# A change to a kernel

A Trainium2 kernel in raw Bass. Each change is traced through the code before it is run; then its result is given, and at the end why.

## The inputs

From the reference program:

~~~python
D_MODEL = 1024
BATCH = 1
SEQ = 256
DEPTH = 2
GRID_W = 64
CTX_LEN = 256
NORM_EPS = 1e-6
ROPE_THETA = 10000.0
Q_BLOCK = 128
GDN_HEADS = 8
GDN_DK = 64
GDN_DV = 64
GDN_CONV = 5
GDN_CHUNK = 64
GDN_QK_W = GDN_HEADS * GDN_DK
GDN_V_W = GDN_HEADS * GDN_DV
MLA_HEADS = 8
MLA_NOPE = 64
MLA_ROPE = 32
MLA_V = 64
MLA_Q_LORA = 256
MLA_KV_LORA = 128
NA_HEADS = 8
NA_DIM = 64
NA_WIN_H = 8
NA_WIN_W = 16
NA_W = NA_HEADS * NA_DIM
GQA_HEADS = 8
GQA_KV_HEADS = 2
GQA_DIM = 64
D_FF = -(-(8 * D_MODEL) // (3 * 256)) * 256
EVEN_SPLITS = (2 * GDN_QK_W + GDN_V_W, GDN_V_W, 2 * GDN_HEADS, 2 * GDN_HEADS, MLA_Q_LORA, MLA_KV_LORA, MLA_ROPE)
ODD_SPLITS = (NA_W, NA_W, NA_W, GQA_HEADS * GQA_DIM, GQA_KV_HEADS * GQA_DIM, GQA_KV_HEADS * GQA_DIM)
IN_EVEN = sum(EVEN_SPLITS)
IN_ODD = sum(ODD_SPLITS)
MIX_EVEN = GDN_V_W + MLA_HEADS * MLA_V
MIX_ODD = NA_W + GQA_HEADS * GQA_DIM
N_EVEN = (DEPTH + 1) // 2
N_ODD = DEPTH // 2
HEAD_DIM = 64
ATTN_WIDTH = D_MODEL // 2
KV_HEADS = 2
def setup_inputs(seed=0):
    out = dict(first_inputs(seed))
    for name, value in second_inputs(seed + 1).items():
        if name != "x":
            out[name + "_2"] = value
    return out
def setup_inputs(seed=0):
    import zlib
    import numpy as np
    out = dict(_drawn_inputs(seed))
    spreads = {}
    factors = {'mla_q_norm': 4.703,
     'mla_kv_norm': 2.98,
     'na_rpb': 12.351,
     'gqa_q_norm': 4.458,
     'gqa_k_norm': 4.477,
     'conv_ln_b_2': 4.665,
     'gdn_out_norm': 2.921}
    for name, (base, spread) in spreads.items():
        noise = np.random.default_rng([zlib.crc32(name.encode()), seed]).standard_normal(out[name].shape)
        drawn = base * np.exp(spread * noise) if base else spread * noise
        out[name] = jnp.asarray(drawn.astype(out[name].dtype))
    for name, factor in factors.items():
        out[name] = (out[name] * factor).astype(out[name].dtype)
    return out
~~~

## The kernel

This version passes the check below. Parts that the changes do not touch are left out, as marked.

~~~python
from contextlib import ExitStack
from dataclasses import dataclass
import concourse.bass as bass
from concourse import mybir
import numpy as np
F32 = mybir.dt.float32
I32 = mybir.dt.int32
ALU = mybir.AluOpType
ACT = mybir.ActivationFunctionType
AX = mybir.AxisListType.X
P = 128
D = 1024
KT = D // P
S = 256
T2 = 2 * S
GRID = 64
FF = 2816
# ... lines 18 to 23 left out
CB = 16
# ... lines 25 to 28 left out
SPARSE_ATTENTION = 7168
def columns(width, start=0):
    return [list(range(start + P * i, start + P * (i + 1))) for i in range(width // P)]
# ... lines 32 to 38 left out
def pack_tiles(w, tiles, rows=None):
    rows = np.arange(w.shape[0]) if rows is None else rows
    out = []
    for t in tiles:
        t = np.array(t)
        b = np.zeros((len(rows), P), np.float32)
        b[:, t >= 0] = w[rows][:, t[t >= 0]]
        out.append(b.reshape(-1, P, P))
    return np.concatenate(out)
def pack_rows(w, tiles):
    b = pack_tiles(w, tiles)
    n = len(tiles)
    return np.ascontiguousarray(b.reshape(n, -1, P, P).transpose(1, 0, 2, 3)).reshape(-1, P, P)
# ... lines 52 to 57 left out
def weight_blocks(x):
# ... lines 59 to 68 left out
    out.append(np.zeros((-sum(len(a) for a in out) % CB, P, P), np.float32))
    out.append(mods[5])
# ... lines 71 to 82 stand in the diff
        out.append((in_quarters, interleaved)[i](pack_tiles(x["w_ffn_gate"][i], columns(FF)), pack_tiles(x["w_ffn_up"][i], columns(FF)), KT))
        out.append(np.zeros((-sum(len(a) for a in out) % CB, P, P), np.float32))
# ... lines 85 to 175 left out
    at, out = 0, {}
# ... lines 177 to 205 left out
    def __init__(self, sem):
        self.sem, self.n = sem, 0
    def reserve(self, k):
        b = self.n
        self.n += k
        return b
def need(eng, deps):
    for sig, count in deps:
        if count > 0:
            eng.wait_ge(sig.sem, count)
class Plan:
    ENGINES = ("sync", "gpsimd", "scalar", "vector", "tensor")
    def __init__(self, nc, ctx, const_at, vector_at, n_blocks):
# ... lines 219 to 226 left out
        self.psum = ctx.enter_context(nc.psum_tensor("banks", [P, 8, 512], F32))
# ... lines 228 to 230 left out
        self.last_use = {}
        self.steps = {"vector": self.counter("vector_order"), "scalar": self.counter("scalar_order"), "gpsimd": self.counter("gpsimd_order")}
    def sbuf(self, name, n, dt=F32):
        return self.ctx.enter_context(self.nc.sbuf_tensor(name, [P, n], dt))[:, :]
    def counter(self, name):
        if name not in self.counters:
            self.counters[name] = Counter(self.ctx.enter_context(self.nc.semaphore(name)))
        return self.counters[name]
    def c(self, name):
        at, n = self.const_at[name]
        return self.const[:, at:at + n]
    def v(self, name):
        at, n = self.vector_at[name]
        return self.vec[:, at:at + n]
    def bank(self, n, width=512):
        return self.psum[:, n, 0:width]
    def next_blocks(self, n, done):
        first = self.taken
        self.taken += n
# ... lines 250 to 255 stand in the diff
        c = i // CB
        if c > self.seen_chunk:
            pe.wait_ge(self.chunk_arrived[c % RING].sem, 16 * (c // RING + 1))
            self.seen_chunk = c
    def add(self, **programs):
        self.programs.append(programs)
# ... lines 262 to 269 left out
def matmul_stage(K, n_m, n_k, rhs, T, evac, deps, who=None, k_ready=None, rows=None, banks=(0, 1, 2, 3), squares=False):
    who = who or (lambda m: "scalar")
    made, out = K.counter("products"), {e: K.counter(f"taken_out_by_{e}") for e in ("scalar", "vector")}
    b = made.reserve(n_m)
    after = []
# ... lines 275 to 277 left out
    first = [K.next_blocks(n_k, (made, b + m + 1)) for m in range(n_m)]
# ... lines 279 to 317 left out
    K.add(tensor=tensor, scalar=taker("scalar"), vector=sum_squares if squares else taker("vector"))
# ... lines 319 to 324 left out
def token_stage(K, n_k, width, lhs, n_t, evac, deps, banks=(0, 1, 2, 3)):
    made, out = K.counter("products"), K.counter("taken_out_by_scalar")
    b, e = made.reserve(1), out.reserve(n_t)
    n = -(-width // P)
    first = K.next_blocks(n_k * n, (made, b + 1))
    def tensor(pe):
        need(pe, deps)
        for k in range(n_k):
            K.arrived(pe, first + k * n)
            for t in range(n_t):
                mm = pe.matmul(K.bank(banks[t], width), lhs(k, t), K.block(first + k * n, n)[:, 0:width], start=(k == 0), stop=(k == n_k - 1))
        mm.then_inc(made.sem, 1)
    def scalar(act):
        act.wait_ge(made.sem, b + 1)
        for t in range(n_t):
            evac(act, t, K.bank(banks[t], width)).then_inc(out.sem, 1)
    K.add(tensor=tensor, scalar=scalar)
    return [(out, e + n_t)]
def scale_stage(K, groups, T, lhs, scale, apply, deps, eps="eps", n_apply=None, src_ready=None, sums=None):
# ... lines 344 to 352 left out
        for g, tiles in enumerate(groups):
# ... lines 354 to 370 left out
        for g, tiles in enumerate(groups):
# ... lines 372 to 384 left out
    K.add(scalar=scalar, tensor=tensor, vector=vector)
    return applied, ap, [(applied, ap + (n_apply or len(groups)))]
def token_norm(K, sums, T, apply, deps):
# ... lines 388 to 390 left out
    total, root, inverse = K.psum[:, 4, 0:nt], K.token_root[:, 0:nt], K.token_inverse[:, 0:nt]
    def scalar(act):
        act.wait_ge(summed.sem, su + 1)
        act.activation(root, total, ACT.Sqrt, bias=K.c("eps"), scale=1.0 / D).then_inc(rooted.sem, 1)
    def tensor(pe):
        need(pe, deps)
        for t in range(nt):
            mm = pe.matmul(total[:, t:t + 1], sums[:, t * P:t * P + P], K.c("ones")[:, 0:1], start=True, stop=True)
        mm.then_inc(summed.sem, 1)
        pe.wait_ge(inverted.sem, iv + 1)
        for t in range(nt):
            mm = pe.matmul(K.bank(5)[:, t * P:t * P + P], inverse[:, t:t + 1].to_broadcast([P, P]), K.c("ident"), start=True, stop=True)
        mm.then_inc(spread.sem, 1)
    def vector(dve):
        dve.wait_ge(rooted.sem, ro + 1)
        dve.reciprocal(inverse, root).then_inc(inverted.sem, 1)
        dve.wait_ge(spread.sem, sp + 1)
        apply(dve, 0, K.bank(5, T), lambda ins: ins.then_inc(applied.sem, 1))
    K.add(scalar=scalar, tensor=tensor, vector=vector)
# ... lines 410 to 416 stand in the diff
    def apply(dve, g, r, emit):
        for k in range(KT):
            for hf in halves:
                o = hf * S - lo
# ... lines 421 to 426 stand in the diff
        for k in range(KT):
            act.wait_ge(applied.sem, ap + k + 1)
            for hf in halves:
                o = hf * S - lo
                ins = act.activation(out[:, k, o:o + S], out[:, k, o:o + S], ACT.Identity, bias=shift(k, hf))
            ins.then_inc(shifted.sem, 1)
    K.add(scalar=scalar)
    return (lambda k: [(shifted, b + k + 1)]), [(shifted, b + KT)]
def residual(K, h, T, lo, y, gain, deps):
# ... lines 436 to 448 left out
    applied, ap, ready = token_norm(K, K.sums[:, 0:T], T, apply, deps)
    return ready, lambda k: [(applied, ap + k + 1)]
class Modulation:
    def __init__(self, K, layer, n, silu, mod, product_bank, turned_bank, row=None):
        self.K, self.layer, self.n, self.silu, self.mod = K, layer, n, silu, mod
        self.banks = product_bank, turned_bank
        self.sig = [K.counter(x) for x in ("mod_product", "mod_kept", "mod_turned", "mod_added")]
        self.at = [x.reserve(1 if i else KT) for i, x in enumerate(self.sig)]
        self.first = [K.next_blocks(16, (self.sig[0], self.at[0] + k + 1)) for k in range(KT)]
        self.row = K.root[:, self.at[1] % 2, :] if row is None else row
    def after(self, i):
        return [(self.sig[i], self.at[i] + (1 if i else KT))]
    def product(self, pe, lo=0, hi=KT):
# ... lines 462 to 479 left out
    def add(self, dve):
        need(dve, self.after(2))
        bias = self.K.v("b_mod").rearrange("p (l n j m) -> p l n j m", l=2, n=3, j=4)[:, self.layer, self.n]
        two = self.K.bank(self.banks[1]).rearrange("p (m j c x) -> p j m c x", m=4, j=4, c=2)[:, :, :, :, 0]
        out = self.mod[:, self.layer, 16 * self.n:16 * self.n + 16, :].rearrange("p (j m) c -> p j m c", j=4)
        dve.tensor_tensor(out=out, in0=two, in1=bc(bias, 3, 2), op=ALU.add).then_inc(self.sig[3].sem, 1)
def first_norm(K, h, piece, gains, gain, shift, out, tokens_ready, rest_of_constants):
    counts = {"squared": KT, "summed": 1, "rooted": 1, "row_inverses": 1, "n_unit": KT, "n_gains": 1, "n_by_scalar": KT // 2, "n_by_vector": KT // 2}
    sg = {n: K.counter(n) for n in counts}
    at = {n: sg[n].reserve(c) for n, c in counts.items()}
    r = K.inverse[:, 0, :]
    halves = lambda k: [(out[:, k, hf * S:hf * S + S], gain(k, hf), shift(k, hf)) for hf in range(2)]
    def tensor(pe):
        piece.product(pe, 0, 4)
        for k in range(KT):
            pe.wait_ge(sg["squared"].sem, at["squared"] + k + 1)
            mm = pe.matmul(K.bank(5), K.c("ones"), out[:, k, :], start=(k == 0), stop=(k == KT - 1))
        mm.then_inc(sg["summed"].sem, 1)
        piece.product(pe, 4, KT)
        piece.turn(pe)
# ... lines 500 to 504 left out
        act.activation(r, K.bank(5), ACT.Sqrt, bias=K.c("eps"), scale=1.0 / D).then_inc(sg["rooted"].sem, 1)
# ... lines 506 to 528 left out
    K.add(tensor=tensor, scalar=scalar, vector=vector)
# ... lines 530 to 536 left out
    K.add(vector=vector)
# ... lines 538 to 546 left out
def attention_stage(K, rounds, outs, deps, buf, beside=None):
# ... lines 548 to 550 left out
    sg = {x: K.counter(x) for x in names}
    at = {x: sg[x].reserve(c) for x, c in names.items()}
# ... lines 553 to 556 left out
    maximum, total, inverse = small[:, 0:4], small[:, 4:8], small[:, 8:12]
# ... lines 558 to 561 left out
        nk = rounds[r].n // P
        eng.wait_ge(sg["turned"].sem, at["turned"] + i + 1)
        if r >= 2:
            eng.wait_ge(sg["weighed"].sem, at["weighed"] + r - 1)
        o, ps = probT[:, i % 4, 0:nk, :], K.bank(4 + j, rounds[r].n).rearrange("p (k n) -> p k n", k=nk)
        ins = eng.tensor_copy(o, ps) if by[i] else eng.activation(o, ps, ACT.Copy)
# ... lines 568 to 592 left out
                mm.then_inc(sg["turned"].sem, 1)
# ... lines 594 to 625 left out
                act.wait_ge(sg["turned"].sem, at["turned"] + i - 3)
# ... lines 627 to 640 left out
    def vector(dve):
        for r in range(len(rounds) + 2):
# ... lines 643 to 656 left out
            if r >= 5 and (r - 2) % 4 == 3:
# ... lines 658 to 661 left out
                ps, iv = (a.rearrange("p (a n) -> p a n", a=o.shape[1]) for a in (K.bank(6), spread))
                dve.tensor_tensor(out=o, in0=ps, in1=iv, op=ALU.mult).then_inc(sg["group_out"].sem, 1)
    K.add(tensor=tensor, scalar=scalar, vector=vector)
    return [(sg["group_out"], at["group_out"] + len(outs))]
def rope_stage(K, items, rot, T, deps, tmp):
    turned, done = K.counter("rotated"), K.counter("roped")
    n = len(items)
    b, e = turned.reserve(n), done.reserve(n)
    def tensor(pe):
        need(pe, deps)
        for i, (x, lo, hi, *_) in enumerate(items):
            if i >= 2:
                pe.wait_ge(done.sem, e + i - 1)
            pe.matmul(K.psum[lo:hi, 4 + i % 2, 0:T], rot[lo:hi, lo:hi], x, start=True, stop=True).then_inc(turned.sem, 1)
    def vector(dve):
        step = K.in_turn(dve, "vector")
        need(dve, deps)
        for i, (x, lo, hi, cos, sin, out) in enumerate(items):
            dve.wait_ge(turned.sem, b + i + 1)
# ... lines 681 to 683 left out
            ins.then_inc(done.sem, 1)
            if i < n - 1:
                dve.wait_ge(done.sem, e + i + 1)
    K.add(tensor=tensor, vector=vector)
    return [(done, e + n)]
class TokenProjection:
# ... lines 690 to 702 stand in the diff
        self.at = {c: self.sg[c].reserve(x) for c, x in counts.items()}
        self.begin = K.taken
# ... lines 705 to 711 left out
    def hit(self, name, i):
        return (self.sg[name], self.at[name] + i)
# ... lines 714 to 717 left out
    def add_weights(self, dve, p, name="vector"):
        K, sg = self.K, self.sg
# ... lines 720 to 733 left out
        lo, hi = self.groups[g]
# ... lines 735 to 745 left out
        K, n = self.K, self.n
# ... lines 747 to 760 left out
        return pe.matmul(self.bank[i], left, b, start=(p == 0), stop=(p == n - 1))
    def pairs(self, pe, lo, hi, banks_free=None):
# ... lines 763 to 772 left out
            mm.then_inc(self.sg["f_products"].sem, 1)
# ... lines 774 to 778 left out
            self.product(pe, n - 1, i).then_inc(self.sg["f_products"].sem, 1)
    def turn(self, pe, tiles):
        scaled = {2: ("taken_out_by_vector", 1), 3: ("taken_out_by_vector", 2), 0: ("taken_out_by_vector", 3), 1: ("taken_out_by_scalar", 1)}
        for half in (1, 0):
            for k in tiles:
# ... lines 784 to 786 left out
                if not half:
                    mm.then_inc(self.sg["turned"].sem, 1)
    def norm(self, act):
        sg, y = self.sg, self.y
        sums, partial, root, inverse = self.K.token_sum, self.K.token_partial, self.K.token_root[:, 0:2], self.K.token_inverse[:, 0:2]
        need(act, [self.final(1)])
        act.activation(y[:, 0], self.bank[1], ACT.Copy).then_inc(sg["f_first"].sem, 1)
        for j, q in enumerate((0, 3, 2, 1)):
# ... lines 795 to 797 left out
            act.activation(self.junk[:, j % 2], y[:, q], ACT.Square, accum_out=sums[:, q:q + 1]).then_inc(sg["squared"].sem, 1)
            if j >= 2:
                half = 3 - j
                need(act, [self.hit("summed", 1)])
                need(act, [self.hit("squared", j + 1)])
                act.activation(root[:, half:half + 1], sums[:, q:q + 1], ACT.Sqrt, bias=partial[:, half:half + 1], scale=1.0 / D).then_inc(sg["rooted"].sem, 1)
        need(act, [self.hit("row_inverses", 2)])
# ... lines 805 to 811 stand in the diff
        need(dve, [self.final(6)])
        step(add(1, 0, 6))
        add(0, 0, 2).then_inc(sg["f_quarters"].sem, 1)
# ... lines 815 to 818 left out
        add(3, 2, 5).then_inc(sg["f_quarters"].sem, 1)
        need(dve, [self.final(4)])
        add(2, 2, 4).then_inc(sg["f_quarters"].sem, 1)
        need(dve, [self.hit("squared", 2)])
# ... lines 823 to 828 stand in the diff
            dve.reciprocal(iv, root[:, half:half + 1]).then_inc(sg["row_inverses"].sem, 1)
            need(dve, [self.hit("row_inverses", 2 - half)])
            for q in (2, 3) if half else (0,):
                dve.tensor_scalar(y[:, q], y[:, q], iv, None, ALU.mult).then_inc(sg["taken_out_by_vector"].sem, 1)
    def residual(self, dve, h, gain, tiles):
        lo = self.half * S
        for k in tiles:
            need(dve, [self.hit("turned", k // 2 * 2 + 2)])
            x = h[:, k, lo:lo + S]
            dve.scalar_tensor_tensor(out=x, in0=self.tile(k), scalar=gain(k, self.half), in1=x, op0=ALU.mult, op1=ALU.add).then_inc(self.sg["applied"].sem, 1)
    def run(self, h, gain, banks_free):
        self.reserve_tail()
        def tensor(pe):
            self.pairs(pe, 0, self.n - 2, {3: banks_free})
            self.last(pe)
            self.turn(pe, range(KT))
        def vector(dve):
# ... lines 846 to 851 stand in the diff
        return self.done()
    def done(self):
# ... lines 854 to 859 stand in the diff
        self.K, self.wide, self.u = K, wide, R.u.rearrange("p (k n) -> p k n", k=KT)
        z = quarters.rearrange("p i n -> p (i n)")
        m = Area(R.m)
        first, second = ([m.get(4, P) for _ in range(3)] for _ in range(2))
        rest = Area(R.u)
        later = [[rest.get(hi - lo, P) for _ in range(3)] for lo, hi in self.GROUPS[1:]]
        third = [m.get(4, P), m.get(4, P), z[:, 0:512].rearrange("p (i n) -> p i n", n=P)]
# ... lines 867 to 880 stand in the diff
        sg = {c: K.counter(c) for c in counts}
        at = {c: sg[c].reserve(x) for c, x in counts.items()}
        b.reserve_tail()
        hit = lambda name, i: (sg[name], at[name] + i)
# ... lines 885 to 891 stand in the diff
                if i:
                    need(pe, [a.hit("applied", 2 * i)])
                a.turn(pe, range(2 * i, 2 * i + 2))
                b.pairs(pe, 2 + i, 3 + i)
            for k in range(KT):
                need(pe, [hit("squared", k + 1)])
                mm = pe.matmul(K.bank(3, S), K.c("ones"), self.squares[:, k], start=(k == 0), stop=(k == KT - 1))
# ... lines 899 to 904 stand in the diff
            need(act, [a.hit("applied", KT)])
            for k in range(KT):
                act.activation(self.squares[:, k], h[:, k, 0:S], ACT.Square).then_inc(sg["squared"].sem, 1)
            need(act, [hit("summed", 1)])
            act.activation(root, K.bank(3, S), ACT.Sqrt, bias=K.c("eps"), scale=1.0 / D).then_inc(sg["rooted"].sem, 1)
            for k in range(KT):
                need(act, [hit("applied", k + 1)])
                act.activation(u[:, k, 0:S], u[:, k, 0:S], ACT.Identity, bias=next_shift(k, 0)).then_inc(sg["shifted"].sem, 1)
            b.norm(act)
        def vector(dve):
# ... lines 915 to 920 left out
                if p in (4, 6, 8):
                    b.add_tokens(dve, p // 2 - 2)
# ... lines 923 to 931 stand in the diff
            for k in range(KT):
                dve.scalar_tensor_tensor(out=u[:, k, 0:S], in0=h[:, k, 0:S], scalar=next_gain(k, 0), in1=inverse, op0=ALU.mult, op1=ALU.mult).then_inc(sg["applied"].sem, 1)
# ... lines 934 to 939 stand in the diff
def feed_forward(K, u, T, n_f, hidden, tmp, deps, k_ready, parts):
    made, gated, mixed = K.counter("pairs"), K.counter("gated"), K.counter("hidden")
    b, g, h = made.reserve(2 * n_f), gated.reserve(n_f), mixed.reserve(n_f)
    first = []
    for f in range(n_f):
        first += [K.next_blocks(KT, (made, b + 2 * f + 1)), K.next_blocks(KT, (made, b + 2 * f + 2))]
    def tensor(pe):
        need(pe, deps)
        for i in range(2 * n_f):
            if i >= 4:
                pe.wait_ge(mixed.sem, h + i // 2 - 1)
            for k in range(KT):
                if i == 0:
                    need(pe, k_ready(k))
                K.arrived(pe, first[i] + k)
                mm = pe.matmul(K.bank(i % 4, T), K.block(first[i] + k), u[:, k, 0:T], start=(k == 0), stop=(k == KT - 1))
            mm.then_inc(made.sem, 1)
    def scalar(act):
        for f in range(n_f):
            act.wait_ge(made.sem, b + 2 * f + 1)
            if f >= 2:
                act.wait_ge(mixed.sem, h + f - 1)
            act.activation(tmp[:, f % 2, 0:T], K.bank(2 * f % 4, T), ACT.Silu).then_inc(gated.sem, 1)
    groups = [(lo, min(lo + 4, n_f // 2)) for lo in range(0, n_f // 2, 4)]
    sums, weight_sums, y = parts
    down = TokenProjection(K, hidden, n_f, by_group(sums, groups), weight_sums, y, lambda k: [(mixed, h + k + 1)], groups)
# ... lines 966 to 975 left out
    K.add(tensor=tensor, scalar=scalar, vector=vector)
    return down, [(mixed, h + n_f)]
class WideFeedForward:
    H = KT // 2
    def __init__(self, K, u, n_f, hidden, token_sums, sums, quarters, first_out):
        self.K, self.u, self.n = K, u, n_f
        self.hidden, self.t, self.s, self.z, self.p1 = hidden, token_sums, sums, quarters, first_out
        counts = {"f_weights": n_f, "f_tokens": 4, "f_products": n_f, "f_first": n_f, "f_quarters": n_f, "f_gate": n_f // 2, "f_hidden": n_f // 2}
        self.sg = {c: K.counter(c) for c in counts}
        self.at = {c: self.sg[c].reserve(x) for c, x in counts.items()}
        self.begin = K.taken
        assert self.begin % CB == 0
        for p in range(n_f):
            K.next_blocks(CB, (self.sg["f_products"], self.at["f_products"] + p + 1))
# ... lines 990 to 995 left out
        K, sg, at = self.K, self.sg, self.at
# ... lines 997 to 999 left out
            dve.wait_ge(sg["f_products"].sem, at["f_products"] + p - 1)
# ... lines 1001 to 1007 left out
    def hit(self, name, i):
        return (self.sg[name], self.at[name] + i)
    def ready(self, k):
        return [self.hit("f_hidden", k // 2 + 1)]
    def run(self, deps, k_ready, second_half, meanwhile, down):
        K, sg, at, H, u, n = self.K, self.sg, self.at, self.H, self.u, self.n
# ... lines 1014 to 1028 left out
                    pe.wait_ge(sg["f_quarters"].sem, at["f_quarters"] + p - 1)
# ... lines 1030 to 1044 left out
            product(0, 4).then_inc(sg["f_products"].sem, 1)
# ... lines 1046 to 1049 left out
            product(1, 4).then_inc(sg["f_products"].sem, 1)
# ... lines 1051 to 1053 left out
                product(p, 3).then_inc(sg["f_products"].sem, 1)
        def scalar(act):
            for p in range(n):
                act.wait_ge(sg["f_products"].sem, at["f_products"] + p + 1)
                if p:
                    act.wait_ge(sg["f_quarters"].sem, at["f_quarters"] + p)
                act.activation(self.p1, self.outs(p)[1], ACT.Copy).then_inc(sg["f_first"].sem, 1)
                if p % 2 == 0:
                    act.wait_ge(sg["f_quarters"].sem, at["f_quarters"] + p + 1)
# ... lines 1063 to 1068 stand in the diff
            dve.wait_ge(sg["f_tokens"].sem, at["f_tokens"] + 2)
            dve.tensor_tensor(out=t2, in0=u[:, H:, S:], in1=t1, op=ALU.subtract).then_inc(sg["f_tokens"].sem, 1)
# ... lines 1071 to 1074 left out
            for p in range(n):
                o = self.outs(p)
                dve.wait_ge(sg["f_first"].sem, at["f_first"] + p + 1)
# ... lines 1078 to 1084 left out
                dve.tensor_tensor(out=z[:, 1:3], in0=z[:, 1:6:4], in1=o["3,4"], op=ALU.add).then_inc(sg["f_quarters"].sem, 1)
                if p % 2:
                    dve.wait_ge(sg["f_quarters"].sem, at["f_quarters"] + p + 1)
# ... lines 1088 to 1091 left out
                else:
                    down.a.add_weights(dve, p + 2 - n)
# ... lines 1094 to 1100 stand in the diff
    def get(self, *shape):
        n = int(np.prod(shape))
        for r in self.regions:
            if r[1] + n <= r[0].shape[-1]:
                ap = r[0][:, r[1]:r[1] + n]
                r[1] += n
                if len(shape) == 1:
                    return ap
                names = "abcd"[:len(shape)]
                return ap.rearrange(f"p ({' '.join(names)}) -> p {' '.join(names)}", **{x: y for x, y in zip(names, shape)})
        raise ValueError(f"no room for {shape}: {[(r[0].shape, r[1]) for r in self.regions]}")
# ... lines 1112 to 1119 left out
    sg = {n: K.counter(n) for n in per}
    at = {n: sg[n].reserve(c * NP) for n, c in per.items()}
# ... lines 1122 to 1437 left out
    K.add(tensor=tensor, scalar=scalar, vector=vector, gpsimd=gpsimd)
    return [(sg[n], at[n] + per[n] * NP) for n in ("g_o_out", "g_uw_out")] + fills[-1].after(3)
def even_projections(K, R, u, k_ready, qkvT, gate, qd, kvd, kpe, ktok, vtok, pads, conv, narrow, low_squares):
    G = R.gate
# ... lines 1442 to 1444 left out
    NF = 19
# ... lines 1446 to 1448 left out
    sg = {n: K.counter(n) for n in counts}
    at = {n: sg[n].reserve(c) for n, c in counts.items()}
    gates_first = K.next_blocks(KT, (sg["e_gates"], at["e_gates"] + 1))
    first = [K.next_blocks(KT, (sg["e_product"], at["e_product"] + f + 1)) for f in range(NF)]
    ab = K.bank(7, 384).rearrange("p (t n) -> p t n", t=4)
    sums = K.bank(7, 256)
# ... lines 1455 to 1564 left out
        act.activation(lg, lg, ACT.Exp, scale=-1.0).then_inc(sg["e_small"].sem, 1)
# ... lines 1566 to 1669 left out
    K.add(tensor=tensor, scalar=scalar, vector=vector, gpsimd=gpsimd)
# ... lines 1671 to 1680 left out
    ready = [(sg[n], at[n] + counts[n]) for n in ("e_last", "e_factors", "e_key", "e_unit", "e_turn_out")]
    return ready, [(sg["e_low"], at["e_low"] + 2)], last
def output_norm(K, O, gate, deps):
    squared, summed, rooted, done = (K.counter(n) for n in ("o_square", "o_sum", "o_root", "o_gated"))
# ... lines 1685 to 1688 left out
    def tensor(pe):
        for i in range(4):
            pe.wait_ge(squared.sem, sq + i + 1)
            pe.matmul(K.bank(4 + i), K.c("halves"), squares[i], start=True, stop=True).then_inc(summed.sem, 1)
    def scalar(act):
        need(act, deps)
        for i in range(4):
            act.activation(squares[i], O[:, i, :], ACT.Square).then_inc(squared.sem, 1)
        for i in range(4):
            act.wait_ge(summed.sem, su + i + 1)
            act.activation(roots[i], K.bank(4 + i), ACT.Sqrt, bias=K.c("eps"), scale=1.0 / 64).then_inc(rooted.sem, 1)
# ... lines 1700 to 1708 left out
    K.add(tensor=tensor, scalar=scalar)
    return [(done, dn + 16)], [(rooted, ro + 4)], beside
def even_mixer(K, R, u, k_ready, mod_pieces):
    T = T2
    area = Area(R.arena)
# ... lines 1714 to 1718 left out
    G = R.gate
    ya = Area(R.y)
    B = {"ktok": ya.get(4, 512), "vtok": ya.get(4, 512)}
    projected, low_ready, last_gate = even_projections(K, R, u, k_ready, qkvT, gate, qd, kvd, kpe, B["ktok"], B["vtok"], pads, conv,
                                                       R.extra[:, 0:P].rearrange("p (t n) -> p t n", t=4), R.extra[:, 512:1024])
    early = Area(R.arena[:, 10240:], R.m[:, 2048:], K.square.rearrange("p i n -> p (i n)"), K.inverse.rearrange("p i n -> p (i n)"))
# ... lines 1725 to 1746 left out
    K.add(gpsimd=clear_states)
    ready = projected + [(zero, z + 1)]
    pairs = (((0, 0), (1, 1)), ((0, 1), (1, 0)), ((0, 2), (1, 3)), ((0, 3), (1, 2)))
    ready = delta_stage(K, B, G, pairs, [mod_pieces.pop(0)(6, 7) for _ in pairs], last_gate, ready)
# ... lines 1751 to 1756 left out
    values = ma.get(4, 512)
    buf = attention_buffers(K, ma)
    tmp = ma.get(2, 2, S)
    ready = latent_up(K, qd, kvd, kpe, q, k, values, tmp, ready + low_ready, rooted, normalise)
# ... lines 1761 to 1767 left out
    ready = attention_stage(K, rounds, outs, ready, buf, lambda dve, r: normalise(dve, r + 8))
# ... lines 1769 to 1771 left out
    sg = {n: K.counter(n) for n in counts}
    at = {n: sg[n].reserve(c) for n, c in counts.items()}
# ... lines 1774 to 1844 left out
    K.add(tensor=tensor, scalar=scalar, vector=vector, gpsimd=gpsimd)
    return [(sg["l_taken"], at["l_taken"] + 16), (sg["l_roped"], at["l_roped"] + 4), (spread, sp + 16)]
def attention_buffers(K, area):
    return area.get(4, 512), area.get(4, 4, P), K.small, area.get(512)
def head_squares(K, gq, gk, deps):
    made = K.counter("h_squares")
    b = made.reserve(2)
    def scalar(act):
        need(act, deps)
        act.activation(K.square.rearrange("p i n -> p (i n)"), gq.rearrange("p i n -> p (i n)"), ACT.Square).then_inc(made.sem, 1)
        act.activation(K.inverse[:, 1], gk[:, 0], ACT.Square).then_inc(made.sem, 1)
    K.add(scalar=scalar)
    return [(made, b + 2)]
def head_norms(K, gq, gk, scaled_gain, tmp, squares_made):
    counts = {"h_sums": 1, "h_roots": 1, "h_normed": 2, "h_turned": 1, "h_roped": 1}
    sg = {n: K.counter(n) for n in counts}
    at = {n: sg[n].reserve(c) for n, c in counts.items()}
# ... lines 1862 to 1869 left out
    def scalar(act):
        act.wait_ge(sg["h_sums"].sem, at["h_sums"] + 1)
        act.activation(flat, K.psum[:, 4:6, :].rearrange("p i n -> p (i n)"), ACT.Sqrt, bias=K.c("eps"), scale=1.0 / 64)
        act.activation(K.inverse[:, 0], K.bank(6), ACT.Sqrt, bias=K.c("eps"), scale=1.0 / 64).then_inc(sg["h_roots"].sem, 1)
# ... lines 1874 to 1878 left out
    def vector(dve):
# ... lines 1880 to 1886 left out
        dve.scalar_tensor_tensor(out=gk[:, 0], in0=gk[:, 0], scalar=K.v("gqa_k_norm"), in1=K.inverse[:, 0], op0=ALU.mult, op1=ALU.mult).then_inc(sg["h_normed"].sem, 1)
# ... lines 1888 to 1893 left out
        dve.tensor_tensor(out=tmp[:, 0, 0:S], in0=K.bank(6, S), in1=sin, op=ALU.mult)
        step(dve.tensor_tensor(out=tmp[:, 1, 0:S], in0=gk[:, 0, lat], in1=cos, op=ALU.mult))
# ... lines 1896 to 1910 stand in the diff
    turns, roped = head_norms(K, gq, gk, scaled_gain, tmp, squares_made)
    table_ready = bias_window(K, R, table_loaded)
    r = matmul_stage(K, 4, KT, lambda k: u[:, k, :], T2, lambda e, m, ps: e.activation(nk[:, m, :], ps, ACT.Copy), r)
# ... lines 1914 to 1920 stand in the diff
                    v=lambda j, kt, i=i: nv[:, kt, 64 * (2 * i + j):64 * (2 * i + j) + 64], n=T2,
# ... lines 1922 to 1937 left out
def bias_window(K, R, deps):
    done = K.counter("bias_ready")
# ... lines 1940 to 1966 left out
    def scalar(act):
        act.wait_ge(a.sem, ab + 1)
        K.in_turn(act, "scalar")(act.activation(quarter, ang, ACT.Abs))
        act.activation(R.dsa_sin, ang, ACT.Sin)
        act.activation(R.dsa_cos, quarter, ACT.Sin, bias=K.c("half_pi"), scale=-1.0).then_inc(b.sem, 1)
# ... lines 1972 to 2259 left out
class Regions:
    pass
def program(nc, weights, const, vectors, x, p_in, rows, rpb, positions, out, const_at, vector_at, n_blocks):
    with ExitStack() as ctx:
# ... lines 2264 to 2326 left out
        def gain(layer, s):
            return lambda k, hf: gains[:, layer, s, k, hf:hf + 1]
        def shift(layer, part):
            return lambda k, hf: mod[:, layer, 8 * part + k, hf:hf + 1]
        kr = first_norm(K, h, Modulation(K, 0, 0, silu, mod, 4, 6), gain_products(0, (0,)), gain(0, 0), shift(0, 0), u, have, rest_of_constants)
# ... lines 2332 to 2340 left out
        wide_hidden, quarters, s0 = fa.get(22, T2), fa.get(6, S), [fa.get(4 * P) for _ in range(4)]
        s1, first_out = [fa.get(4 * P) for _ in range(4)], fa.get(S)
# ... lines 2343 to 2349 stand in the diff
                fa = Area(*regions)
                self.weight_sums, self.token_sums = [[fa.get(512) for _ in range(4)] for _ in range(2)], [fa.get(4, P) for _ in range(3)]
                self.token_sums = by_group(self.token_sums, groups)
                self.mix, self.groups, self.n_early, self.last = mix, groups, n_early, []
            def ahead(self, ready):
# ... lines 2355 to 2365 left out
            def run(self, gain, r):
# ... lines 2367 to 2377 left out
                return to.run(h, gain, r)
        token_y = R.y[:, 0:4 * 512].rearrange("p (q n) -> p q n", q=4)
# ... lines 2380 to 2392 stand in the diff
                K.add(tensor=lambda pe: last_piece.product(pe, 6, 8), scalar=last_piece.keep)
# ... lines 2394 to 2398 left out
            if layer == 0:
                down = WideDown(K, R, wide, wide_hidden, FF // P, (s0, s1), quarters)
# ... lines 2401 to 2407 stand in the diff
                hidden, tmp = fa.get(22, T), fa.get(2, T)
                parts = [fa.get(11, P) for _ in range(3)], [[fa.get(512) for _ in range(4)] for _ in range(2)], token_y
                down, r = feed_forward(K, u, T, FF // P, hidden, tmp, [], kr, parts)
                root_table(K)
                r, tiles = down.run(h, gain(layer, 3), r)
# ... lines 2413 to 2424 left out
        for layer in range(2):
            def plain(name, layer=layer):
                return lambda k, hf: K.v(name)[:, 8 * layer + k:8 * layer + k + 1]
            kr, _ = modulated_norm(K, h, S, S, plain("norm_mix_pre"), None, u2, [], tiles)
            wo = OutProjection(R.mix2, [(0, 2), (2, 4)], 2, (R.arena[:, SPARSE_ATTENTION:],))
            r = sparse_mixer(K, R, layer, u2, r, kr, wo.ahead)
            r, tiles = wo.run(plain("norm_mix_post"), r)
            kr, _ = modulated_norm(K, h, S, S, plain("norm_mlp_pre"), None, u2, [], tiles)
# ... lines 2433 to 2527 left out
~~~

## The check

Each version is built for the chip and then run in the instruction-level simulator with its race detector on. The run must end, and the outputs must be finite and agree with the reference within bounds. A version can fail by a data race, a semaphore race, a deadlock, NaN or inf, wrong values, a read of memory that it has not written, or a refusal by the build. The simulator fills memory that was never written with NaN and refuses most reads of bytes that still belong to an earlier tile.

## Change 1, to the kernel above

~~~diff
--- before.py
+++ after.py
@@ -71,12 +71,12 @@
     for i in range(2):
         if i == 1:
             w = x["w_in_odd"][0]
+            out.append(pack_tiles(w, columns(128, 2048)))
+            out.append(pack_rows(w, columns(128, 2176)))
             out.append(pack_tiles(w, paired(1536)))
-            out.append(pack_tiles(w, columns(128, 2048)))
             out.append(pack_tiles(w, columns(512)))
             out.append(pack_tiles(w, columns(512, 512)))
             out.append(pack_rows(w, columns(512, 1024)))
-            out.append(pack_rows(w, columns(128, 2176)))
             rows = np.concatenate([np.arange(512)] + [np.array(t) for t in paired(512)])
             out.append(np.zeros((-sum(len(a) for a in out) % CB, P, P), np.float32))
             out.append(pack_rows(x["w_out_odd"][0][rows], columns(D)))
@@ -250,6 +250,8 @@
         for c in range(first // CB, self.taken // CB + 1):
             self.last_use[c] = done
         return first
+    def hold(self, i, done):
+        self.last_use[i // CB] = done
     def block(self, i, n=1):
         return self.ring[:, i // CB % RING, i % CB * P:(i % CB + n) * P]
     def arrived(self, pe, i):
@@ -410,7 +412,7 @@
     return applied, ap, [(applied, ap + KT)]
 def root_table(K):
     K.add(scalar=lambda act: act.activation(K.spare, K.c("eps"), ACT.Sqrt))
-def modulated_norm(K, h, T, lo, gain, shift, out, deps, src_ready=None):
+def modulated_norm(K, h, T, lo, gain, shift, out, deps, src_ready=None, beside=None):
     shifted = K.counter("shifted")
     b = shifted.reserve(KT)
     halves = range(lo // S, 2) if T == T2 or lo else range(2)
@@ -421,6 +423,8 @@
                 ins = dve.scalar_tensor_tensor(out=out[:, k, o:o + S], in0=h[:, k, hf * S:hf * S + S], scalar=gain(k, hf), in1=r[:, o:o + S], op0=ALU.mult, op1=ALU.mult)
             emit(ins)
     applied, ap, ready = scale_stage(K, [[h[:, k, lo:lo + T] for k in range(KT)]], T, K.c("ones"), 1.0 / D, apply, deps, n_apply=KT, src_ready=src_ready)
+    if beside:
+        K.add(**beside)
     if shift is None:
         return (lambda k: [(applied, ap + k + 1)]), ready
     def scalar(act):
@@ -690,13 +694,13 @@
     BANK = {1: 4, 2: 5, 3: 6, 4: 7, 5: 0, 6: 1, 7: 2}
     TURNED = (5, 6, 7, 3)
     LAST = (1, 2, 6, 7, 5, 4, 3)
-    def __init__(self, K, x, n_k, token_sums, weight_sums, y, k_ready, groups, ahead=1, half=1, turned=(5, 6, 7, 3), junk=None, sets_free=()):
+    def __init__(self, K, x, n_k, token_sums, weight_sums, y, k_ready, groups, ahead=1, half=1, turned=(5, 6, 7, 3), junk=None, sets_free=(), banks=None):
         self.K, self.n, self.k_ready, self.groups = K, n_k // 2, k_ready, groups
         self.t, self.s, self.y, self.ahead, self.half, self.turned, self.sets_free = weight_sums, token_sums, y, ahead, half, turned, sets_free
         self.junk = K.square if junk is None else junk
         a = x.rearrange("p (i j) (c n) -> p i j c n", j=2, c=2)
         self.a11, self.a12, self.a21, self.a22 = (a[:, :, j, c] for c in range(2) for j in range(2))
-        self.bank = {i: K.bank(b) for i, b in self.BANK.items()}
+        self.bank = {i: K.bank(b) for i, b in (banks or self.BANK).items()}
         n = self.n
         counts = {"f_weights": n, "f_tokens": len(groups), "f_products": n + 5, "f_first": 1, "f_quarters": 4}
         self.sg = {c: K.counter(c) for c in counts}
@@ -805,7 +809,7 @@
         act.activation(y[:, 1], y[:, 1], ACT.Copy, scale=inverse[:, 0:1]).then_inc(sg["taken_out_by_scalar"].sem, 1)
     def combine(self, dve):
         sg, y, bank = self.sg, self.y, self.bank
-        sums, partial, root, inverse = self.K.token_sum, self.K.token_partial, self.K.token_root[:, 0:2], self.K.token_inverse[:, 0:2]
+        sums, partial = self.K.token_sum, self.K.token_partial
         step = self.K.in_turn(dve, "vector")
         add = lambda q, x, i: dve.tensor_tensor(out=y[:, q], in0=y[:, x], in1=bank[i], op=ALU.add)
         need(dve, [self.hit("f_first", 1)])
@@ -823,6 +827,9 @@
         dve.tensor_scalar(partial, sums[:, 0:4:3], 1.0 / D, EPS, ALU.mult, ALU.add).then_inc(sg["summed"].sem, 1)
         need(dve, [self.final(3)])
         add(1, 1, 3).then_inc(sg["f_quarters"].sem, 1)
+    def scale(self, dve):
+        sg, y = self.sg, self.y
+        root, inverse = self.K.token_root[:, 0:2], self.K.token_inverse[:, 0:2]
         for half in (1, 0):
             iv = inverse[:, half:half + 1]
             need(dve, [self.hit("rooted", 2 - half)])
@@ -846,6 +853,7 @@
             for p in range(2, self.n):
                 self.add_weights(dve, p)
             self.combine(dve)
+            self.scale(dve)
             self.residual(dve, h, gain, range(KT))
         K = self.K
         K.add(tensor=tensor, scalar=self.norm, vector=vector)
@@ -854,6 +862,66 @@
         return [self.hit("applied", KT)], lambda k: [self.hit("applied", k + 1)]
 def by_group(sums, groups):
     return [tuple(a[:, lo:hi] for a in sums) for lo, hi in groups]
+class ContextKeys:
+    def __init__(self, K, u, gk, gv):
+        self.K, self.u, self.gk, self.gv = K, u, gk, gv
+        self.made = K.counter("products")
+        self.at = self.made.reserve(2)
+        self.first = K.next_blocks(2 * KT, (self.made, self.at + 2))
+    def keys(self, pe, lo, bank):
+        for k in range(KT):
+            self.K.arrived(pe, self.first + k)
+            mm = pe.matmul(bank[:, 0:S], self.K.block(self.first + k), self.u[:, k, lo:lo + S], start=(k == 0), stop=(k == KT - 1))
+        return mm
+    def values(self, pe, tokens, banks):
+        for t, b in zip(tokens, banks):
+            for k in range(KT):
+                self.K.arrived(pe, self.first + KT + k)
+                mm = pe.matmul(self.K.bank(b, P), self.u[:, k, t * P:t * P + P], self.K.block(self.first + KT + k), start=(k == 0), stop=(k == KT - 1))
+        return mm
+    def early_keys(self, ready):
+        def tensor(pe):
+            need(pe, ready(KT - 1))
+            self.keys(pe, 0, self.K.bank(0)).then_inc(self.made.sem, 1)
+        return tensor
+    def early_values(self, pe):
+        self.values(pe, range(2), (1, 2)).then_inc(self.made.sem, 1)
+    def take_early(self, act):
+        out = self.out
+        act.wait_ge(self.made.sem, self.at + 1)
+        act.activation(self.gk[:, 0, 0:S], self.K.bank(0, S), ACT.Copy).then_inc(out.sem, 1)
+        act.wait_ge(self.made.sem, self.at + 2)
+        for t in range(2):
+            ins = act.activation(self.gv[:, t], self.K.bank(1 + t, P), ACT.Copy)
+        ins.then_inc(out.sem, 1)
+    def reserve_taken(self):
+        self.out = self.K.counter("taken_out_by_scalar")
+        self.out_at = self.out.reserve(2)
+        return [(self.out, self.out_at + 2)]
+    def late_keys(self):
+        K = self.K
+        made, out = K.counter("products"), K.counter("taken_out_by_scalar")
+        m, o = made.reserve(1), out.reserve(1)
+        def scalar(act):
+            act.wait_ge(made.sem, m + 1)
+            act.activation(self.gk[:, 0, S:], K.bank(7, S), ACT.Copy).then_inc(out.sem, 1)
+        K.add(tensor=lambda pe: self.keys(pe, S, K.bank(7)).then_inc(made.sem, 1), scalar=scalar)
+        return [(out, o + 1)]
+    def late_values(self, banks_free):
+        K = self.K
+        made, out = K.counter("products"), K.counter("taken_out_by_scalar")
+        m, o = made.reserve(1), out.reserve(1)
+        K.hold(self.first, (made, m + 1))
+        def tensor(pe):
+            need(pe, banks_free)
+            self.values(pe, range(2, 4), (5, 6)).then_inc(made.sem, 1)
+        def scalar(act):
+            act.wait_ge(made.sem, m + 1)
+            for t in range(2):
+                ins = act.activation(self.gv[:, 2 + t], K.bank(5 + t, P), ACT.Copy)
+            ins.then_inc(out.sem, 1)
+        K.add(tensor=tensor, scalar=scalar)
+        return [(out, o + 1)]
 class WideDown:
     GROUPS = [(0, 4), (4, 8), (8, 11)]
     def __init__(self, K, R, wide, hidden, n_k, weight_sums, quarters):
@@ -867,14 +935,14 @@
         fourth = [x[:, 0:3] for x in first]
         self.wide_done = [wide.hit("f_products", wide.n)]
         ready = lambda k: wide.ready(k)
-        common = dict(weight_sums=weight_sums, k_ready=ready, groups=self.GROUPS, junk=z[:, 512:1536].rearrange("p (i n) -> p i n", i=2))
+        common = dict(banks={1: 0, 2: 1, 3: 2, 4: 4, 5: 5, 6: 6, 7: 7}, weight_sums=weight_sums, k_ready=ready, groups=self.GROUPS, junk=z[:, 512:1536].rearrange("p (i n) -> p i n", i=2))
         ys = [R.y[:, 2048 * i:2048 * i + 2048].rearrange("p (q n) -> p q n", q=4) for i in range(2)]
         self.a = TokenProjection(K, hidden[:, :, 0:S], n_k, [first] + later, y=ys[0], half=0, turned=(3, 3, 3, 3),
                                  sets_free=[wide.hit("f_products", wide.n - 1), wide.hit("f_products", wide.n)], **common)
         free = self.a.final(4)
         self.b = TokenProjection(K, hidden[:, :, S:], n_k, [second, third, fourth], y=ys[1], half=1, ahead=3, sets_free=[free, free], **common)
         self.squares = R.y[:, 0:2048].rearrange("p (k n) -> p k n", k=KT)
-    def run(self, h, gain, next_gain, next_shift, banks_free):
+    def run(self, h, gain, next_gain, next_shift, banks_free, keys):
         K, a, b, u, n = self.K, self.a, self.b, self.u, self.a.n
         a.reserve_tail()
         counts = {"squared": KT, "summed": 1, "rooted": 1, "applied": KT, "shifted": KT}
@@ -885,7 +953,7 @@
         root, inverse = K.root[:, 0, 0:S], K.inverse[:, 0, 0:S]
         banks = {1: [a.hit("f_first", 1)], 2: [a.hit("f_quarters", 1)], 3: [a.hit("f_quarters", 4)]}
         def tensor(pe):
-            a.pairs(pe, 0, n - 2, {1: banks_free})
+            a.pairs(pe, 0, n - 2, {1: banks_free[0], 4: banks_free[1]})
             a.last(pe)
             b.pairs(pe, 0, 2, banks)
             for i in range(4):
@@ -899,6 +967,8 @@
             mm.then_inc(sg["summed"].sem, 1)
             b.pairs(pe, 6, n - 2)
             b.last(pe)
+            need(pe, [b.hit("f_first", 1)])
+            keys.early_keys(lambda k: [hit("shifted", k + 1)])(pe)
             b.turn(pe, range(KT))
         def scalar(act):
             a.norm(act)
@@ -923,9 +993,10 @@
             a.combine(dve)
             b.add_weights(dve, 0)
             b.add_weights(dve, 1)
+            a.scale(dve)
             for i in range(4):
+                b.add_weights(dve, 2 + i)
                 a.residual(dve, h, gain, range(2 * i, 2 * i + 2))
-                b.add_weights(dve, 2 + i)
             b.add_weights(dve, 6)
             need(dve, [hit("rooted", 1)])
             step(dve.reciprocal(inverse, root))
@@ -934,6 +1005,7 @@
             for p in range(7, n):
                 b.add_weights(dve, p)
             b.combine(dve)
+            b.scale(dve)
             b.residual(dve, h, gain, range(KT))
         K.add(tensor=tensor, scalar=scalar, vector=vector)
         return (lambda k: [hit("shifted", k + 1)]), *b.done()
@@ -1063,6 +1135,7 @@
                     act.activation(self.hidden[:, p:p + 2, :].rearrange("p f n -> p (f n)"), z[:, 0:4].rearrange("p i n -> p (i n)"), ACT.Silu).then_inc(sg["f_gate"].sem, 1)
         def vector(dve):
             step = K.in_turn(dve, "vector")
+            self.add_weights(dve, 0)
             need(dve, k_ready(KT - 1))
             dve.tensor_tensor(out=t3, in0=u[:, H:, S:], in1=u[:, 0:H, S:], op=ALU.subtract).then_inc(sg["f_tokens"].sem, 1)
             dve.tensor_tensor(out=t1, in0=u[:, 0:H, S:], in1=u[:, 0:H, 0:S], op=ALU.subtract).then_inc(sg["f_tokens"].sem, 1)
@@ -1094,7 +1167,7 @@
                 if p == 9:
                     down.a.add_tokens(dve, 0)
         K.add(tensor=tensor, scalar=scalar, vector=vector)
-        return [self.hit("f_quarters", n)]
+        return [self.hit("f_quarters", n - 1)], [self.hit("f_quarters", n)]
 class Area:
     def __init__(self, *regions):
         self.regions = [[r, 0] for r in regions]
@@ -1896,15 +1969,19 @@
         dve.tensor_tensor(out=gk[:, 0, lat], in0=tmp[:, 0, 0:S], in1=tmp[:, 1, 0:S], op=ALU.add).then_inc(sg["h_roped"].sem, 1)
     K.add(tensor=sums, scalar=scalar, vector=vector)
     return turns, [(sg["h_roped"], at["h_roped"] + 1)]
-def odd_mixer(K, R, u, deps, k_ready, table_loaded, ahead):
-    area = Area(R.arena, R.y)
-    nq, gq, nk, gk = area.get(4, S), area.get(4, S), area.get(4, T2), area.get(1, T2)
-    nv, gv = area.get(4, 512), area.get(4, P)
-    buf = attention_buffers(K, area)
-    tmp = area.get(2, T2)
+def odd_buffers(K, R):
+    area, b = Area(R.arena[:, 0:10820], R.y), Regions()
+    b.nq, b.gq, b.nk, b.gk = area.get(4, S), area.get(4, S), area.get(4, T2), area.get(1, T2)
+    b.nv, b.gv = area.get(4, 512), area.get(4, P)
+    b.attention = attention_buffers(K, area)
+    b.tmp = area.get(2, T2)
+    return b
+def odd_mixer(K, R, B, keys, u, deps, k_ready, table_loaded, ahead):
+    nq, gq, nk, gk, nv, gv, buf, tmp = B.nq, B.gq, B.nk, B.gk, B.nv, B.gv, B.attention, B.tmp
     lat = slice(S, T2)
     r = matmul_stage(K, 4, KT, lambda k: u[:, k, lat], S, lambda e, m, ps: e.activation(gq[:, m, :], ps, ACT.Copy), deps, k_ready=k_ready)
-    rk = matmul_stage(K, 1, KT, lambda k: u[:, k, :], T2, lambda e, m, ps: e.activation(gk[:, 0, :], ps, ACT.Copy), [], banks=(7,))
+    rk = keys.late_keys()
+    rv = keys.late_values(r)
     squares_made = head_squares(K, gq, gk, rk)
     r = matmul_stage(K, 4, KT, lambda k: u[:, k, lat], S, lambda e, m, ps: e.activation(nq[:, m, :], ps, ACT.Copy, scale=0.125), r)
     scaled_gain = K.small[:, 12:13]
@@ -1914,7 +1991,7 @@
     K.add(tensor=turns)
     tokens = lambda k, t: u[:, k, t * P:t * P + P]
     r = token_stage(K, KT, 512, tokens, 4, lambda e, t, ps: e.activation(nv[:, t], ps, ACT.Copy), r)
-    r = token_stage(K, KT, P, tokens, 4, lambda e, t, ps: e.activation(gv[:, t], ps, ACT.Copy), r) + roped
+    r = r + rv + roped
     table = R.table
     part = lambda j: slice(64 * j, 64 * j + 64)
     rounds = [Round(q=lambda j, i=i, t=t: nq[part(j), i, t * P:t * P + P], k=lambda j, i=i: nk[part(j), i, :],
@@ -2343,7 +2420,6 @@
         token_sums = [y[:, 2 * i:2 * i + 2, :].rearrange("p k n -> p (k n)").rearrange("p (k n) -> p k n", k=4) for i in range(4)]
         wide = WideFeedForward(K, u, FF // P, wide_hidden, token_sums, (s0, s1), quarters, first_out)
         r, tiles = residual(K, h, T2, 0, y, gain(0, 1), r)
-        K.add(vector=lambda dve: wide.add_weights(dve, 0))
         K.add(tensor=lambda pe: last_piece.product(pe, 1, 6))
         class OutProjection:
             def __init__(self, mix, groups, n_early, regions):
@@ -2380,13 +2456,11 @@
         for layer in range(2):
             T, lo = (T2, 0) if layer == 0 else (S, S)
             if layer == 1:
-                kr, _ = modulated_norm(K, h, S, S, gain(1, 0), shift(1, 0), u[:, :, S:], [], tiles)
-                full = R.arena
-                R.arena = full[:, 0:10820]
-                R.mixed = full[:, 10820:10820 + KT * S].rearrange("p (k n) -> p k n", k=KT)
+                early = keys.reserve_taken()
+                kr, _ = modulated_norm(K, h, S, S, gain(1, 0), shift(1, 0), u[:, :, S:], [], tiles, beside={"tensor": keys.early_values, "scalar": keys.take_early})
+                R.mixed = R.arena[:, 10820:10820 + KT * S].rearrange("p (k n) -> p k n", k=KT)
                 wo = OutProjection(R.mixed, [(0, 3), (3, 4)], 3, (R.u, R.y[:, 2048:]))
-                r = odd_mixer(K, R, u, r, kr, table_loaded, wo.ahead)
-                R.arena = full
+                r = odd_mixer(K, R, odd, keys, u, r + early, kr, table_loaded, wo.ahead)
                 r, tiles = wo.run(gain(1, 1), r)
             kr, _ = modulated_norm(K, h, T, lo, gain(layer, 2), shift(layer, 3), u, [], tiles)
             if layer == 0:
@@ -2401,7 +2475,9 @@
                 r = wide.run([], kr, last_piece.after(1), {"tensor": last_piece.turn, "vector": last_piece.add, "done": last_piece.after(3)}, down)
                 gain_stage(K, last_piece.after(3), gain_products(1, (0, 1, 2, 3)))
                 root_table(K)
-                first_ready, r, tiles = down.run(h, gain(0, 3), gain(1, 0), shift(1, 0), r)
+                odd = odd_buffers(K, R)
+                keys = ContextKeys(K, u, odd.gk, odd.gv)
+                _, r, tiles = down.run(h, gain(0, 3), gain(1, 0), shift(1, 0), r, keys)
                 table_loaded = bias_load(K, R, rpb, r)
             else:
                 fa = Area(R.arena)
~~~

### Trace

1. The hunks, in order.
- Packing: the 8 GQA key blocks and 8 GQA value blocks move to the head of the odd weights.
- `hold` rewrites one chunk's `last_use`.
- `modulated_norm` gets `beside`, added after its scale stage.
- `TokenProjection` gets `banks`, and `combine` is split into `combine` and `scale`. `run` calls both.
- `ContextKeys` is new: banks 0, 1, 2, 7, 5, 6; counters `products` and `taken_out_by_scalar`; destinations gk and gv.
- `WideDown`: bank map {1:0, 2:1, 3:2, 4:4, 5:5, 6:6, 7:7}, two bank-free waits, early keys, and a new Vector order.
- `wide.add_weights(dve, 0)` moves inside `wide.run`, which now returns two lists.
- `odd_buffers` and `odd_mixer` use early and late keys and values. The arena swap goes away.

2. Weight order. `ContextKeys` takes `2 * KT` = 16 blocks before `odd_mixer` takes any. The stream must be 8 key blocks, then 8 value blocks. `pack_tiles(w, columns(128, 2048))` gives 8, and `pack_rows` of one tile gives 8 ordered by k. `keys` reads first+k and `values` reads first+8+k, which match. Then gq, nq, nk and nv take 32 each, matching paired(1536), 512, 512 and 512. The total stays 144 = 9 chunks. nv starts at offset 112, so its four-block reads stay inside one 16-block chunk.

3. Is `first` aligned, so that `hold` covers one whole chunk? `WideFeedForward` asserts its begin is a multiple of 16 and takes 22 chunks. The two down projections follow with 11 pair positions each. Their block-taking line is left out, but 22*8 = 176 = 11 chunks each. So keys fill exactly one chunk, c. `next_blocks` sets c and c+1, gq overwrites c+1, and `hold` sets c to the late value count. No later call touches c.

4. Could holding c starve the ring? Before the late values, the PE needs only gq's chunks c+1 and c+2. Chunk c+RING waits for c, so any RING of 3 or more works. The value is in a left-out line. `arrived` skips the wait for c later because it was passed in `early_keys`, and the slot is not reloaded before `m + 1`.

5. Counter order on `products`. At construction 2 are reserved; on the PE the early keys come in `down.run` and the early values come after the layer-1 scale stage. Then gq has 4, late keys 1, late values 1, nq 4. Reservation order equals PE order. On `taken_out_by_scalar`, both tails are reserved in `down.run`, then `reserve_taken` adds 2, then gq's 4, 1, 1 and nq's. ACT issues them in that order.

6. Early keys write bank 0. Its previous content is b's product 1, read by `act.activation(y[:, 0], self.bank[1], ACT.Copy)`. The printed `combine` adds read products 2, 3, 4, 5 and 6. The line `need(pe, [b.hit("f_first", 1)])` orders the overwrite. The operand u[:, k, 0:S] is covered by `ready(KT - 1)`, meaning shifted count 8. ACT does those shifts before `b.norm`, so there is no cycle. The turns use 5, 6, 7 and 3, which leaves bank 0 intact until `take_early`.

7. Do b's turns into 5, 6, 7 now overwrite products 5, 6, 7 too early? The first turn waits for `taken_out_by_vector`, incremented in `scale`. `scale` waits for `rooted`, which waits for the squares of the finished quarters. The adds that read those banks come before `scale` in the Vector queue, which the Trainium skill's VectorE page describes as starting each held op only after earlier ones, and the engine is strict FIFO per the TensorE page. The quarter additions themselves carry increments that ACT's squares depend on. The turns therefore follow the reads. For a, all turns use bank 3, which no product now uses; `K.bank(3, S)` for the sum waits for squares made after `a.hit("applied", KT)`.

8. Wide to down. Wide waits for `f_quarters` ≥ p-1 before position p, so two bank sets alternate. Position 22 would need 21 = n-1, exactly what guards products 1 to 3, and 4 waits for 22. This is right if even positions use banks 0 to 3 and `pairs` goes from 1 to 7; `outs` and `pairs` are left out. From a to b, the map is the same for both, so the waits {1, 2, 3} keep their meaning.

9. Vector order in `WideDown`, as a deadlock question. `b.add_weights(0)` and (1) now precede `a.scale`. They wait for `a.final(4)`, which `combine` has already met. Then i=0: weights 2 need b's pair 0, which the PE issues before any a turn. i=2: weights 4 need pair 2, issued after a turn 0, which needs only `a.scale`. i=3: weights 5 need pair 3, behind applied ≥ 2, given by residual 0. Weights 6 need pair 4, behind applied ≥ 4, given by residual 1. This assumes two alternating sets, as `weight_sums` holds. No cycle appears.

10. Does `scale` still run everywhere? `TokenProjection.run` and `WideDown.run` call it for their projections. Its root and inverse are defined inside it; `combine` keeps only sums and partial. b's root is written only in `b.norm`, which waits on b's combine, after `a.scale`.

11. `wide.add_weights(dve, 0)` now follows the norm on Vector. The last modulation piece's PE products do not wait for wide weights, so its chunks can still be freed. The PE sees f_weights later, nothing else.

12. Early values, banks 1 and 2. They held b's products 2 and 3, read in `combine`. The PE reaches them after the scale stage's matmuls, whose squares need the residual `tiles`, after `combine`. The sources are the context half of u, while the norm writes u[:, :, S:]. ACT's `take_early` waits at+1 and at+2. It sits before the shifts and depends on none of them. gq then waits for `r + early`, so banks 0 to 2 are evacuated first. The scale stage's banks are in left-out lines.

13. Buffers: nq 0, gq 1024, nk 2048, gk 4096, nv 4608, gv 6656 to 7168; attention 7168 to 9216, the 2048-wide piece in R.y, then 512 to 9728, tmp to 10752 < 10820. This is the former layout. gk and gv are written once b has finished with the hidden area. gv is now written before `bias_window`; its body is left out, so that access cannot be closed fully.

14. Late keys, bank 7: b's turns there were read by residual, and the PE has passed gq's `k_ready`. Late values, banks 5 and 6: `head_norms` later writes banks 4 to 6. Are they evacuated? ACT issues the late value copies before `head_squares`, and ACT is strict FIFO, with `h_squares` raised by the later instructions. `sums` takes `squares_made`. gk's context half is covered for the squares by `need(act, rk)`, a higher count of the same counter.

15. Attention waits for `r + rv + roped`, covering both halves of gv. `wo.ahead` reuses R.u after the nv stage, later on the PE than all key and value reads.

16. Nothing printed fails. The riskiest new access is the PE writing bank 0 while b's combination runs, closed by `need(pe, [b.hit("f_first", 1)])`. What remains are left-out lines, among them `outs`, the order in `pairs`, and the body of `bias_window`. The forecast is a pass.

Verdict before the run: it passes the check (chance of passing: 79 in 100).

### Result

The version passed the check. It also gave the right result on a Trainium2 chip.

## Why change 1 passed

A near version failed with a data race:

~~~text
PsumBankConflict: PSUM bank conflict (core 0): PE WRITE(banks) and the earlier Activation READ(banks) both use PSUM bank 0, partitions 0-31, and nothing orders them: the earlier instruction is Activation instruction #362 and engine PE is only synchronized with Activation instructions through #361.
Prior Instruction I-1638 : ACT Activation wait:S[f_products]>=48 out=[dt.float32@branch_set+2048:[[4096, 128], [1, 512]]] in=[dt.float32@banks_set:[[4096, 128], [1, 512]], 0, 1, 0] func=ActivationFunctionType.Copy  update:S[f_first]++1
[cut]
~~~

From that version to this one:

~~~diff
--- before.py
+++ after.py
@@ -915,9 +915,9 @@
         def tensor(pe):
             need(pe, banks_free)
-            self.values(pe, range(2, 4), (0, 1)).then_inc(made.sem, 1)
+            self.values(pe, range(2, 4), (5, 6)).then_inc(made.sem, 1)
         def scalar(act):
             act.wait_ge(made.sem, m + 1)
             for t in range(2):
-                ins = act.activation(self.gv[:, 2 + t], K.bank(t, P), ACT.Copy)
+                ins = act.activation(self.gv[:, 2 + t], K.bank(5 + t, P), ACT.Copy)
             ins.then_inc(out.sem, 1)
         K.add(tensor=tensor, scalar=scalar)
@@ -968,4 +968,5 @@
             b.pairs(pe, 6, n - 2)
             b.last(pe)
+            need(pe, [b.hit("f_first", 1)])
             keys.early_keys(lambda k: [hit("shifted", k + 1)])(pe)
             b.turn(pe, range(KT))
@@ -1981,4 +1982,5 @@
     r = matmul_stage(K, 4, KT, lambda k: u[:, k, lat], S, lambda e, m, ps: e.activation(gq[:, m, :], ps, ACT.Copy), deps, k_ready=k_ready)
     rk = keys.late_keys()
+    rv = keys.late_values(r)
     squares_made = head_squares(K, gq, gk, rk)
     r = matmul_stage(K, 4, KT, lambda k: u[:, k, lat], S, lambda e, m, ps: e.activation(nq[:, m, :], ps, ACT.Copy, scale=0.125), r)
@@ -1990,5 +1992,5 @@
     tokens = lambda k, t: u[:, k, t * P:t * P + P]
     r = token_stage(K, KT, 512, tokens, 4, lambda e, t, ps: e.activation(nv[:, t], ps, ACT.Copy), r)
-    r = keys.late_values(r) + roped
+    r = r + rv + roped
     table = R.table
     part = lambda j: slice(64 * j, 64 * j + 64)
~~~

The riskiest spot is PSUM bank 0 at the end of the second down projection. With `banks={1: 0, 2: 1, ...}`, b's product 1 lies there, and ACT reads it in `b.norm`: `act.activation(y[:, 0], self.bank[1], ACT.Copy)`, which raises `f_first`. The early keys then overwrite bank 0. This version holds the PE with `need(pe, [b.hit("f_first", 1)])`.

The near version lacks that line. Its message gives an ACT read with `wait:S[f_products]>=48` and `update:S[f_first]++1`. 48 = 22 (wide) + 16 (a: 11+5) + 10 (9 pairs, then b's product 1 in `LAST`), so the read is b's. The PE was synchronized only through #361, likely the last shift, which ACT issues just before `b.norm`; the early keys' wait on `shifted` reaches no further. The PE write is not identified by id, but the early keys are the only printed PE write to bank 0 between b's product 1 and b's turns. Every later one follows the turns, whose waits on `taken_out_by_vector` already imply `f_first`.

The rule comes from the message and the PSUM page: two engines on one bank and quadrant must be ordered. The other differing lines concern the late values. In the near version they wrote banks 0 and 1 after waiting for the value stage's evacuations, so the message does not point at them. The near version was not run on a chip; the skill page says such a collision corrupts data there.

The trace in hindsight. Step 6 decided it, and step 16 named the same access and line.

Step 9's "which needs only `a.scale`" is right for turn 0; for the turns of tiles 4 to 7, `scaled` in `turn` also lists `("taken_out_by_scalar", 1)`, raised by `a.norm` on ACT. That follows `row_inverses` from `a.scale`, so no cycle arises.

Step 7 leans on held instructions. The order is really carried by the `f_quarters`, `squared`, `rooted` and `taken_out_by_vector` increments.

Steps 4 (RING), 8 (`outs`, `pairs`), 9 (set alternation), 11, 12 (scale-stage banks), 13 (`bias_window`), 14 (body of `sums`) and 15 (`wo.ahead`) rested on left-out lines. The pass settles those doubts for the simulator, and the chip run gave the right result.

To carry over. When a matmul is inserted that reuses a PSUM bank another engine evacuates, check that the PE waits for that evacuation's increment or for a later one that already implies it. A wait on an earlier instruction of the same engine, here `shifted`, does not cover it.
